# A change to a kernel

A Trainium2 kernel in Tile. Each change is traced through the code before it is run; then its result is given, and at the end why.

## The inputs

From the reference program:

~~~python
D_MODEL = 1024
BATCH = 1
SEQ = 1024
DEPTH = 2
GRID_W = 64
CTX_LEN = 256
N_GROUPS = 4
GROUP_W = D_MODEL // N_GROUPS
HEAD_DIM = 64
N_HEADS = GROUP_W // HEAD_DIM
NA_WIN_ROWS = 8
NA_WIN_COLS = 16
SGU_CHUNK = 128
DIFF_QK_DIM = HEAD_DIM // 2
ROPE_BASE = 10000.0
D_FF = 4 * D_MODEL
Q_BLOCK = 128
EPS = 1e-6
COL_FOURIER = 0
COL_NA = GROUP_W
COL_SGU = 4 * GROUP_W
COL_DIFF = 6 * GROUP_W
D_IN = 9 * GROUP_W
kernel_name = "hymba_style_fourier_na_sgu_diffattn_dit"
_drawn_inputs = setup_inputs
def setup_inputs(seed: int = 0) -> dict:
    key = jax.random.key(seed)
    ks = jax.random.split(key, 24)
    f32 = jnp.float32
    def nrm(k, shape, s):
        return jax.random.normal(k, shape, f32) * s
    return {
        "x": nrm(ks[0], (BATCH, SEQ, D_MODEL), 1.0),
        "c": nrm(ks[1], (BATCH, D_MODEL), 1.0),
        "ctx": nrm(ks[2], (BATCH, CTX_LEN, D_MODEL), 1.0),
        "c_ctx": nrm(ks[3], (D_MODEL,), 1.0),
        "ada_w": nrm(ks[4], (DEPTH, D_MODEL, 6 * D_MODEL), 0.5 * D_MODEL ** -0.5),
        "ada_b": nrm(ks[5], (DEPTH, 6 * D_MODEL), 0.01),
        "norm1_g": 1.0 + nrm(ks[6], (DEPTH, D_MODEL), 0.02),
        "norm2_g": 1.0 + nrm(ks[7], (DEPTH, D_MODEL), 0.02),
        "w_in": nrm(ks[8], (DEPTH, D_MODEL, D_IN), D_MODEL ** -0.5),
        "w_out": nrm(ks[9], (DEPTH, D_MODEL, D_MODEL), D_MODEL ** -0.5),
        "na_rpb": nrm(ks[10], (DEPTH, N_HEADS, 2 * NA_WIN_ROWS - 1, 2 * NA_WIN_COLS - 1), 0.1),
        "sgu_ln_g": 1.0 + nrm(ks[11], (DEPTH, GROUP_W), 0.02),
        "sgu_ln_b": nrm(ks[12], (DEPTH, GROUP_W), 0.02),
        "sgu_w": nrm(ks[13], (DEPTH, N_HEADS, SGU_CHUNK, SGU_CHUNK), SGU_CHUNK ** -0.5),
        "sgu_b": 1.0 + nrm(ks[14], (DEPTH, N_HEADS, SGU_CHUNK), 0.02),
        "diff_lq1": nrm(ks[15], (DEPTH, DIFF_QK_DIM), 0.1),
        "diff_lk1": nrm(ks[16], (DEPTH, DIFF_QK_DIM), 0.1),
        "diff_lq2": nrm(ks[17], (DEPTH, DIFF_QK_DIM), 0.1),
        "diff_lk2": nrm(ks[18], (DEPTH, DIFF_QK_DIM), 0.1),
        "diff_subln_g": 1.0 + nrm(ks[19], (DEPTH, HEAD_DIM), 0.02),
        "w_ff1": nrm(ks[20], (DEPTH, D_MODEL, D_FF), D_MODEL ** -0.5),
        "w_ff2": nrm(ks[21], (DEPTH, D_FF, D_MODEL), D_FF ** -0.5),
        "final_g": 1.0 + nrm(ks[22], (D_MODEL,), 0.02),
    }
def setup_inputs(seed=0):
    import zlib
    import numpy as np
    out = dict(_drawn_inputs(seed))
    spreads = {}
    factors = {'norm1_g': 8.0,
     'norm2_g': 4.533,
     'na_rpb': 41.314,
     'sgu_ln_g': 8.0,
     'sgu_ln_b': 8.0,
     'sgu_b': 8.0,
     'diff_lq1': 8.0,
     'diff_lk1': 8.0,
     'diff_lq2': 8.0,
     'diff_lk2': 8.0,
     'diff_subln_g': 64.0,
     'final_g': 8.069}
    for name, (base, spread) in spreads.items():
        noise = np.random.default_rng([zlib.crc32(name.encode()), seed]).standard_normal(out[name].shape)
        drawn = base * np.exp(spread * noise) if base else spread * noise
        out[name] = __import__('jax').numpy.asarray(drawn.astype(out[name].dtype))
    for name, factor in factors.items():
        out[name] = (out[name] * factor).astype(out[name].dtype)
    return out
~~~

## The kernel

This version passes the check below. Parts that the changes do not touch are left out, as marked.

~~~python
# ... lines 1 to 4 stand in the diff
import concourse.tile as tile
from concourse import mybir
from concourse._compat import with_exitstack
F32 = mybir.dt.float32
F32R = mybir.dt.float32r
I32 = mybir.dt.int32
ACTF = mybir.ActivationFunctionType
ALU = mybir.AluOpType
AX = mybir.AxisListType.X
PSUM = bass.MemoryType.PSUM
DRAM = bass.MemoryType.DRAM
P = 128
D = 1024
KT = 8
NX = 1024
NC = 256
NT = NX + NC
DEPTH = 2
EPS = 1e-6
GELU_A = 0.044715
# ... lines 25 to 46 stand in the diff
        return tp.tile(list(shape), dt, tag="t2k", name=name)
    def f2k(name, dt=F32, shape=(P, 512)):
        return tp.tile(list(shape), dt, tag="f2k", bufs=4, name=name)
    def acc(name="acc"):
        return pp.tile([P, 512], F32, tag="acc", bufs=2, name=name)
    def pvp(name="pv"):
        return pp.tile([P, 512], F32, tag="pv", bufs=1, name=name)
    def trp(name="tr"):
        return pp.tile([P, 512], F32, tag="tr", bufs=2, name=name)
    def sps(name="s"):
        return pp.tile([P, 512], F32, tag="s", bufs=3, name=name)
    ident = perm.tile([P, P], F32, name="ident")
    dma(out=ident, in_=T["ident"])
    swap = perm.tile([P, P], F32, name="swap")
    dma(out=swap, in_=T["swap"])
    ones = perm.tile([P, 2], F32, name="ones")
    V.memset(ones, 1.0)
    bones = perm.tile([P, 2], F32, name="bones")
    dma(out=bones, in_=T["bones"])
    def rsqrt(src, n, scale, name, eps=EPS):
        a = sp.tile([P, n], F32, tag=f"rs_a{n}", name="rs_a")
        y = sp.tile([P, n], F32, tag=f"rs_y{n}", name=name)
        u = sp.tile([P, n], F32, tag=f"rs_u{n}", name="rs_u")
        if eps == 0.0 and scale == 1.0:
            a = src
        else:
            V.tensor_scalar(out=a, in0=src, scalar1=scale, scalar2=eps, op0=ALU.mult, op1=ALU.add)
        V.tensor_scalar(out=y.bitcast(I32), in0=a.bitcast(I32), scalar1=-0.5,
                        scalar2=1597463007.0, op0=ALU.mult, op1=ALU.add)
        for _ in range(3):
            V.scalar_tensor_tensor(out=u, in0=y, scalar=-0.5, in1=y, op0=ALU.mult, op1=ALU.mult)
            V.tensor_tensor(out=u, in0=u, in1=a, op=ALU.mult)
            V.scalar_tensor_tensor(out=y, in0=u, scalar=1.5, in1=y, op0=ALU.add, op1=ALU.mult)
        return y
    def split(raw, hi, lo, eng=None):
        act(out=hi, in_=raw, func=ACTF.Copy)
        (eng or G).tensor_tensor(out=lo, in0=raw, in1=f(hi), op=ALU.subtract)
    def load_w(src, shape):
        raw = wp.tile(shape, F32, tag="wr", bufs=2, name="wr")
        hi = wp.tile(shape, F32R, tag="wh", bufs=2, name="wh")
        lo = wp.tile(shape, F32R, tag="wl", bufs=2, name="wl")
        dma(out=raw, in_=src)
        split(raw, hi, lo)
        return hi, lo
    def mm3(ps, wh, wl, rh, rl, ks, first=True, last=True):
        n = len(ks)
        for i, k in enumerate(ks):
            mm(ps, wh(k), rh(k), start=first and i == 0, stop=False)
            mm(ps, wh(k), rl(k), start=False, stop=False)
            mm(ps, wl(k), rh(k), start=False, stop=last and i == n - 1)
    def new_h(i, name):
        n = BLK[i][1]
        return (hp.tile([P, KT, n], F32R, tag=f"hh{i}", name=f"{name}h{i}"),
                hp.tile([P, KT, n], F32R, tag=f"hl{i}", name=f"{name}l{i}"))
    def inv_rms(x, n):
        ac = t2k("nacc")
        for k in range(KT):
            if k == 0:
                act(out=ac[:, :n], in_=x[:, 0, :], func=ACTF.Square)
            else:
                sq = t2k("nsq")
                act(out=sq[:, :n], in_=x[:, k, :], func=ACTF.Square)
                V.tensor_tensor(out=ac[:, :n], in0=ac[:, :n], in1=sq[:, :n], op=ALU.add)
# ... lines 110 to 115 left out
        for j in range(nt):
            mm(rb[:, j * P:(j + 1) * P], r[:, j:j + 1].to_broadcast([P, P]), ident, start=True, stop=True)
# ... lines 118 to 131 left out
    sc = perm.tile([P, KT, 2], F32, name="sc")
    dma(out=cT, in_=T["cT"])
    act(out=sc, in_=cT, func=ACTF.Tanh, scale=0.5)
    V.scalar_tensor_tensor(out=sc, in0=sc, scalar=1.0, in1=cT, op0=ALU.add, op1=ALU.mult)
    V.tensor_scalar(out=sc, in0=sc, scalar1=0.5, scalar2=None, op0=ALU.mult)
    scs = perm.tile([P, KT, 4], F32R, name="scs")
    act(out=scs[:, :, 0:2], in_=sc, func=ACTF.Copy)
    V.tensor_tensor(out=scs[:, :, 2:4], in0=sc, in1=f(scs[:, :, 0:2]), op=ALU.subtract)
    hot = perm.tile([P, 2, 2], F32, name="hot")
# ... lines 141 to 143 left out
    fold = perm.tile([4, 2], F32, name="fold")
    dma(out=fold, in_=T["fold"])
    adas = []
    for l in range(DEPTH):
        m = perm.tile([P, 48, 2], F32, name=f"ada{l}")
        b = perm.tile([P, 48], F32, name=f"adab{l}")
        g1 = perm.tile([P, KT], F32, name=f"n1g{l}")
        g2 = perm.tile([P, KT], F32, name=f"n2g{l}")
        dma(out=b, in_=T["ada_b"][l])
        dma(out=g1, in_=T["norm1_g"][l])
        dma(out=g2, in_=T["norm2_g"][l])
        adas.append((m, b, g1, g2))
    def ada_done(l, n, ps, rows, comb):
        m, b, _, _ = adas[l]
        row = f2k("adar")
        act(out=row[0:rows, :], in_=ps[0:rows, :], func=ACTF.Copy)
        tr = acc("adat")
        for j in range(4):
            mm(tr[:, 2 * j:2 * j + 2], row[0:rows, j * P:(j + 1) * P], comb, start=True, stop=True)
        V.tensor_tensor(out=m[:, 4 * n:4 * n + 4, :], in0=tr[:, 0:8].rearrange("p (j s) -> p j s", s=2),
                        in1=b[:, 4 * n:4 * n + 4].unsqueeze(2).to_broadcast([P, 4, 2]), op=ALU.add)
    def ada_first(n, tag):
        ps = acc("ada")
        wt = hp.tile([P, KT, 512], F32, tag=tag, name="adaw")
# ... lines 168 to 171 left out
        ada_done(0, n, ps, 2, ident[0:2, 0:2])
    def ada_slow(l, n):
        a = [f2k("aa") for _ in range(2)]
        for k in range(KT):
            raw = f2k("ar")
            dma(out=raw, in_=T["ada_w"][l, n, :, k, :])
            for z in range(2):
                if k == 0:
                    V.tensor_scalar(out=a[z], in0=raw, scalar1=sc[:, k, z:z + 1], scalar2=None, op0=ALU.mult)
                else:
                    V.scalar_tensor_tensor(out=a[z], in0=raw, scalar=sc[:, k, z:z + 1], in1=a[z],
                                           op0=ALU.mult, op1=ALU.add)
        return a
    def ada_sum(l, n, a):
# ... lines 186 to 188 left out
        ada_done(l, n, ps, 2, ident[0:2, 0:2])
    def ada_chunk(l, n):
        ps = acc("ada")
        for q in range(4):
            wh, wl = load_w(T["ada_w"][l, n, :, 2 * q:2 * q + 2, :], [P, 2, 512])
            for k in range(2):
                kk = 2 * q + k
                mm(ps[0:4, :], scs[:, kk, :], wh[:, k, :], start=kk == 0, stop=False)
                mm(ps[0:4, :], scs[:, kk, :], wl[:, k, :], start=False, stop=kk == KT - 1)
        ada_done(l, n, ps, 4, fold)
        yield 3.5
    def ada_scale(l, which):
        m, _, g1, g2 = adas[l]
        g = (g1, g2)[which]
        A = perm.tile([P, KT, 2], F32, name=f"A{l}{which}")
        o = 8 if which == 0 else 32
        V.scalar_tensor_tensor(out=A, in0=m[:, o:o + 8, :], scalar=1.0,
                               in1=g.unsqueeze(2).to_broadcast([P, KT, 2]), op0=ALU.add, op1=ALU.mult)
        return A
# ... lines 208 to 226 stand in the diff
        blocks_k = [0, 1, 2]
        def proj(mt, blocks, evac):
            wh, wl = load_w(T["w_inm"][l, mt], [P, KT, P])
            for i in blocks:
                n = BLK[i][1]
                ps = acc("pj")
                mm3(ps[:, :n], lambda k: wh[:, k, :], lambda k: wl[:, k, :],
                    lambda k: h[i][0][:, k, :], lambda k: h[i][1][:, k, :], range(KT))
                evac(i, ps[:, :n], n)
                yield 0.0102 * n
        def proj_v(g, ntt, evac):
            w = [load_w(T["w_inv"][l, g, q], [P, 4, 256]) for q in range(2)]
            for t0 in range(0, ntt, 2):
                ps = acc("pv")
                for t in (t0, t0 + 1):
                    i = min(t // 4, 2)
                    o = t * P - BLK[i][0]
                    pt = ps[:, (t - t0) * 256:(t - t0 + 1) * 256]
                    for k in range(KT):
                        wh, wl = w[k // 4]
                        a, b = h[i][0][:, k, o:o + P], h[i][1][:, k, o:o + P]
                        mm(pt, a, wh[:, k % 4, :], start=k == 0, stop=False)
                        mm(pt, a, wl[:, k % 4, :], start=False, stop=False)
                        mm(pt, b, wh[:, k % 4, :], start=False, stop=k == KT - 1)
                evac(t0, ps.rearrange("p (t c) -> p t c", t=2))
                yield 5.2
        return proj, proj_v
    def put_y(l, yd, ch0, nch, c0, n, hi, lo):
        dma(out=yd[0, ch0:ch0 + nch, c0:c0 + n], in_=f(hi))
        dma(out=yd[1, ch0:ch0 + nch, c0:c0 + n], in_=f(lo))
    def fourier(l, proj, bpool, yd):
        last = l == DEPTH - 1
        for mt in range(2):
            a = bpool.tile([P, NT], F32, tag="fs", bufs=3, name="aT")
# ... lines 261 to 263 left out
            yield from proj(mt, [0, 1] if last else [0, 1, 2], evac)
            bd = f2k("bd")
            dma(out=bd[:, 0:256], in_=T["bdcs"])
            bcos, bsin = bd[:, 0:P], bd[:, P:256]
            if not last:
                fourier_ctx(mt, a[:, NX:NT], bcos, bsin, yd, l)
                yield 2.0
            e = f2k("fe")
            o = f2k("fo")
            rev = a[:, 513:1024][:, ::-1]
            V.tensor_tensor(out=e[:, 1:512], in0=a[:, 1:512], in1=rev, op=ALU.add)
# ... lines 275 to 277 left out
            m2 = sp.tile([P, 2], F32, tag="m2", name="m2")
            V.tensor_reduce(out=m2, in_=e.rearrange("p (n t) -> p t n", t=2), axis=AX, op=ALU.add)
            m3 = sp.tile([P, 2], F32, tag="m3", name="m3")
            V.tensor_tensor(out=m3[:, 0:1], in0=m2[:, 0:1], in1=m2[:, 1:2], op=ALU.subtract)
            V.tensor_tensor(out=m3[:, 0:1], in0=m3[:, 0:1], in1=a[:, 512:513], op=ALU.add)
# ... lines 283 to 286 left out
            mid = sp.tile([P, 1], F32, tag="mid", name="mid")
            V.tensor_scalar(out=mid, in0=pm[:, 0:1], scalar1=1.0 / 256, scalar2=None, op0=ALU.mult)
            rr = f2k("rr", F32R)
# ... lines 290 to 292 left out
            alt = f2k("alt")
            dma(out=alt[0:1, :], in_=T["alt"])
            ah, al = f2k("alth", F32R), f2k("altl", F32R)
            split(alt[0:1, :], ah[0:1, :], al[0:1, :], V)
            t1 = None
            for which, (src, m) in enumerate(((e, bcos), (o, bsin))):
# ... lines 299 to 301 left out
                fc = bpool.tile([P, 2, 512], F32R, tag="fs", bufs=3, name="fc")
# ... lines 303 to 340 left out
        V.tensor_tensor(out=e[:, 1:128], in0=a[:, 1:128], in1=rev, op=ALU.add)
        V.tensor_copy(out=e[:, 0:1], in_=a[:, 0:1])
        V.tensor_tensor(out=o[:, 1:128], in0=a[:, 1:128], in1=rev, op=ALU.subtract)
# ... lines 344 to 351 left out
        V.tensor_tensor(out=lo[:, 0:256], in0=pc[:, 0:256], in1=f(hi)[:, 0:256], op=ALU.subtract)
        act(out=hi[0:1, 256:384], in_=pc[0:1, 256:384], func=ACTF.Copy)
        V.tensor_tensor(out=lo[0:1, 256:384], in0=pc[0:1, 256:384], in1=f(hi)[0:1, 256:384], op=ALU.subtract)
# ... lines 355 to 366 left out
        V.tensor_tensor(out=yl[:, 0:256], in0=ps[:, 0:256], in1=f(yh)[:, 0:256], op=ALU.subtract)
# ... lines 368 to 371 left out
        V.scalar_tensor_tensor(out=q[:, :n], in0=q[:, :n], scalar=1.0 / GELU_A, in1=ps, op0=ALU.add, op1=ALU.mult)
        act(out=q[:, :n], in_=q[:, :n], func=ACTF.Tanh, scale=GELU_A * GELU_B)
        u = f2k(name)
        V.scalar_tensor_tensor(out=u[:, :n], in0=q[:, :n], scalar=1.0, in1=ps, op0=ALU.add, op1=ALU.mult)
        return u
    def sgu(l, proj, proj_v, bpool, yd):
        last = l == DEPTH - 1
# ... lines 379 to 384 left out
        dma(out=sw, in_=T["sgu_w"][l])
# ... lines 386 to 388 left out
        dma(out=lg, in_=T["sgu_ln_g"][l:l + 1, :].to_broadcast([P, 256]))
        dma(out=lb, in_=T["sgu_ln_b"][l:l + 1, :].to_broadcast([P, 256]))
        vn = [bpool.tile([P, 5, 256], F32, tag="fs", bufs=3, name="vn") for _ in range(2)]
        def evac_v(t0, ps):
            u = gelu2(ps.rearrange("p t c -> p (t c)"), 512, "gv").rearrange("p (t c) -> p t c", t=2)
            st = sp.tile([P, 2, 6], F32, tag="bst", name="bst")
# ... lines 395 to 412 left out
        def evac_u(mt):
            def ev(i, ps, n):
# ... lines 415 to 431 left out
                put_y(l, yd, 512 + mt * P, P, BLK[i][0], n, hi[:, :n], lo[:, :n])
            return ev
        for mt in range(2):
            yield from proj(6 + mt, [0, 1] if last else [0, 1, 2], evac_u(mt))
    SC = 32.0 ** -0.5
    BP = [None]
    def evac_vtok(dst, t2k):
        def ev(t0, ps):
            for j in range(2):
                v = t2k("vt", F32R)
                vv = v.rearrange("p (h z d) -> p h z d", h=4, z=2)
                s = ps[:, j, :].rearrange("p (h d) -> p h d", h=4)
                act(out=vv[:, :, 0, :], in_=s, func=ACTF.Copy)
                V.tensor_tensor(out=vv[:, :, 1, :], in0=s, in1=f(vv[:, :, 0, :]), op=ALU.subtract)
                t = t0 + j
                dma(out=dst[t * P:(t + 1) * P].rearrange("t h c -> t (h c)"), in_=f(v))
        return ev
    def diff_scratch(l):
        return dram([2, 256, NT], f"dq{l}"), dram([2, 256, NT], f"dk{l}"), dram([NT, 4, P], f"dv{l}")
    def diff_proj(l, proj, mt, dq, dk):
        last = l == DEPTH - 1
        def evac(dst, isq):
            def ev(i, ps, n):
                o = BLK[i][0]
                if i == 2:
                    hi = f2k("dh", F32R)
                    lo = f2k("dl", F32R)
                    c = SC if isq else 1.0
                    act(out=hi[:, :n], in_=ps, func=ACTF.Copy, scale=c)
                    V.scalar_tensor_tensor(out=lo[:, :n], in0=ps, scalar=c, in1=f(hi)[:, :n],
                                           op0=ALU.mult, op1=ALU.subtract)
                else:
                    raw = f2k("draw")
                    act(out=raw, in_=ps, func=ACTF.Copy)
                    cs = [f2k("cs") for _ in range(2)]
                    for z in range(2):
                        dma(out=cs[z], in_=T["rope"][0 if isq else 1, i, :, z, :])
                    pr = acc("dsw")
                    mm(pr, swap, raw, start=True, stop=True)
                    G.tensor_tensor(out=raw, in0=raw, in1=cs[0], op=ALU.mult)
                    V.tensor_tensor(out=cs[1], in0=pr, in1=cs[1], op=ALU.mult)
                    V.tensor_tensor(out=raw, in0=raw, in1=cs[1], op=ALU.add)
                    hi = f2k("dh", F32R)
                    lo = f2k("dl", F32R)
                    split(raw, hi, lo, V)
                dma(out=dst[0, mt * P:(mt + 1) * P, o:o + n], in_=f(hi)[:, :n])
                dma(out=dst[1, mt * P:(mt + 1) * P, o:o + n], in_=f(lo)[:, :n])
            return ev
        yield from proj(10 + mt, [0, 1, 2], evac(dk, False))
        yield from proj(8 + mt, [0, 1] if last else [0, 1, 2], evac(dq, True))
    def lam_of(l):
# ... lines 483 to 489 left out
        V.tensor_tensor(out=pr, in0=wv[:, :, 0, :], in1=wv[:, :, 1, :], op=ALU.mult)
        s = sp.tile([P, 2], F32, tag="lams", name="lams")
        V.tensor_reduce(out=s, in_=pr, axis=AX, op=ALU.add)
        act(out=s, in_=s, func=ACTF.Exp)
        nl = perm.tile([P, 1], F32, name=f"nlam{l}")
        V.tensor_tensor(out=nl, in0=s[:, 1:2], in1=s[:, 0:1], op=ALU.subtract)
        V.tensor_scalar(out=nl, in0=nl, scalar1=lam_init, scalar2=None, op0=ALU.subtract)
        gd = perm.tile([P, 1], F32, name=f"dg{l}")
        for e in range(2):
            dma(out=gd[64 * e:64 * e + 64, :], in_=T["diff_subln_g"][l])
        V.tensor_scalar(out=gd, in0=gd, scalar1=1.0 - lam_init, scalar2=None, op0=ALU.mult)
        return nl, gd
    def pt_pair():
        return (BP[0].tile([P, 512], F32R, tag="pth", bufs=3, name="pth"),
                BP[0].tile([P, 512], F32R, tag="ptl", bufs=3, name="ptl"))
    def transposes(srcs, dst=None):
# ... lines 506 to 512 stand in the diff
        return h, lo
    def row_stats(n, tag):
        return sp.tile([P, n], F32, tag=tag, name=tag)
    def rep_rows(t, hl, r0, nrow, c0, n):
        b = t[hl, r0:r0 + nrow, c0:c0 + n]
        return bass.AP(tensor=b.tensor, offset=b.offset, ap=[[0, 2], [NT, nrow], [1, n]])
    def both_parts(t, r0, nrow, c0, n):
        b = t[0, r0:r0 + nrow, c0:c0 + n]
        return bass.AP(tensor=b.tensor, offset=b.offset, ap=[[256 * NT, 2], [NT, nrow], [1, n]])
    def diff_attn(l, dq, dk, dv, bpool, yd, nl, gd):
        last = l == DEPTH - 1
        blks = [0, 1] if last else [0, 1, 2]
        ntt = 8 if last else 10
        def unit(qs, ks, qo, kcs, s1):
            E = []
            nk = len(kcs)
            sm = row_stats(2 * nk, f"sm{nk}").rearrange("p (a c) -> p a c", a=2)
            for a in range(2):
                e = bpool.tile([P, NT], F32, tag="e", bufs=4, name="e")
                mx = row_stats(nk, f"mx{nk}")
                pss = []
                for ci, (c0, n) in enumerate(kcs):
# ... lines 535 to 537 left out
                    pss.append(ps)
                nm = row_stats(1, "nm")
                V.tensor_reduce(out=nm, in_=mx, axis=AX, op=ALU.max, negate=True)
                for ci, (c0, n) in enumerate(kcs):
                    act(out=e[:, c0:c0 + n], in_=pss[ci][:, :n], func=ACTF.Exp, bias=nm, accum_out=sm[:, a, ci:ci + 1])
                E.append(e)
            r = row_stats(2, "dr")
            V.tensor_reduce(out=s1, in_=sm, axis=AX, op=ALU.add)
            V.reciprocal(out=r[:, 1:2], in_=s1[:, 1:2])
            V.tensor_scalar(out=r[:, 1:2], in0=r[:, 1:2], scalar1=s1[:, 0:1], scalar2=nl, op0=ALU.mult, op1=ALU.mult)
            c0 = kcs[0][0]
            c1 = kcs[-1][0] + kcs[-1][1]
            V.scalar_tensor_tensor(out=E[1][:, c0:c1], in0=E[1][:, c0:c1], scalar=r[:, 1:2], in1=E[0][:, c0:c1],
                                   op0=ALU.mult, op1=ALU.add)
            return E[1]
        ob = s1 = None
        for hd in range(4):
            par = hd % 2
            if par == 0:
                ob = bpool.tile([P, NT], F32, tag="o", name="o")
                s1 = sp.tile([P, 10, 2, 2], F32, tag="s1", name="s1")
            ks = []
            for a in range(2):
                r0 = hd * 64 + a * 32
                k = bpool.tile([P, NT], F32R, tag="st", bufs=4, name="dks")
                for z in range(2):
                    dma(out=f(k)[64 * z:64 * z + 64, :], in_=rep_rows(dk, z, r0, 32, 0, NT))
                ks.append(k)
            vd = bpool.tile([P, 10, P], F32R, tag="st", bufs=4, name="dvs")
            dma(out=f(vd), in_=dv[:, hd, :].rearrange("(t p) e -> p t e", p=P))
            for i in blks:
                o, n = BLK[i]
                qs = []
                for a in range(2):
                    r0 = hd * 64 + a * 32
                    q = bpool.tile([P, 512], F32R, tag="q", bufs=4, name="dqs")
                    for z in range(2):
                        dma(out=f(q)[64 * z:64 * z + 64, :n], in_=both_parts(dq, r0, 32, o, n))
                    qs.append(q)
# ... lines 577 to 629 left out
    def na_proj(l, proj, proj_v, nq, nk, nv):
        last = l == DEPTH - 1
        yield from proj_v(0, 10, evac_vtok(nv, f2k))
        def evac(mt, dst, isq):
            def ev(i, ps, n):
                o = BLK[i][0]
                hi = f2k("nh", F32R)
                lo = f2k("nl", F32R)
                c = 0.125 if isq else 1.0
                if isq and i < 2:
                    src = ps.rearrange("p (j c q) -> p c j q", j=8, c=4)[:, :, :, ::-1]
                    dh = hi.rearrange("p (c j q) -> p c j q", c=4, j=8)
                    dl = lo.rearrange("p (c j q) -> p c j q", c=4, j=8)
                    for c4 in range(4):
                        act(out=dh[:, c4], in_=src[:, c4], func=ACTF.Copy, scale=c)
                        V.scalar_tensor_tensor(out=dl[:, c4], in0=src[:, c4], scalar=c, in1=f(dh[:, c4]),
                                               op0=ALU.mult, op1=ALU.subtract)
                else:
                    act(out=hi[:, :n], in_=ps, func=ACTF.Copy, scale=c)
                    V.scalar_tensor_tensor(out=lo[:, :n], in0=ps, scalar=c, in1=f(hi)[:, :n],
                                           op0=ALU.mult, op1=ALU.subtract)
                dma(out=dst[0, mt * P:(mt + 1) * P, o:o + n], in_=f(hi)[:, :n])
                dma(out=dst[1, mt * P:(mt + 1) * P, o:o + n], in_=f(lo)[:, :n])
            return ev
        for mt in range(2):
            yield from proj(2 + mt, [0, 1] if last else [0, 1, 2], evac(mt, nq, True))
            yield from proj(4 + mt, [0, 1, 2], evac(mt, nk, False))
# ... lines 657 to 665 left out
        V.tensor_tensor(out=yl3, in0=src, in1=f(yh3), op=ALU.subtract)
        return yh, yl
    def na_attn(l, nq, nk, nv, bpool, yd):
        last = l == DEPTH - 1
# ... lines 670 to 674 left out
        dma(out=padd.rearrange("h r c -> (h r) c"), in_=pad_s)
# ... lines 676 to 680 left out
        for hd in range(4):
# ... lines 682 to 698 left out
            for j in range(8):
                base = padd[hd, 7 - j:23 - j, :]
# ... lines 701 to 714 left out
            for c in range(4):
# ... lines 716 to 733 left out
                for half in range(2):
                    V.tensor_tensor_reduce(out=E[:, half, 0:384], in0=sl[half],
                                           in1=bt[half][:, VAR[c]].rearrange("p a b -> p (a b)"), scale=1.0,
                                           scalar=mc[:, half:half + 1], op0=ALU.add, op1=ALU.max,
                                           accum_out=m[:, half:half + 1])
# ... lines 739 to 741 left out
                for half in range(2):
                    act(out=E[:, half, 384:640], in_=pc[:, half * 256:(half + 1) * 256], func=ACTF.Exp,
                        bias=nm[:, half:half + 1], accum_out=sm[:, half, 0:1])
                    act(out=E[:, half, 0:384], in_=E[:, half, 0:384], func=ACTF.Exp,
                        bias=nm[:, half:half + 1], accum_out=sm[:, half, 1:2])
                r = row_stats(2, "nrr")
                V.tensor_tensor(out=r, in0=sm[:, :, 0], in1=sm[:, :, 1], op=ALU.add)
# ... lines 749 to 752 left out
                PTh, PTl = (bpool.tile([P, NT], F32R, tag="st", bufs=4, name="npt") for _ in range(2))
# ... lines 754 to 765 left out
                for z, y in enumerate(na_out(pso, rs, True)):
                    dma(out=yd[z, 256 + hd * 64:256 + hd * 64 + 64, 0:NX].rearrange("d (r c) -> d r c", c=64)
# ... lines 768 to 770 left out
            if not last:
                pc = acc("nsc")
                E = bpool.tile([P, 2, 640], F32, tag="e", bufs=4, name="ne")
# ... lines 774 to 781 left out
                for t in range(2):
                    act(out=E[:, t, 0:256], in_=pc[:, t * 256:(t + 1) * 256], func=ACTF.Exp, bias=nm[:, t:t + 1],
                        accum_out=sm[:, t:t + 1])
# ... lines 785 to 796 left out
                    mm(dst, vc[:, t, 64:128], H[:, sl_], start=False, stop=t == 1)
                yh, yl = na_out(pso, rs, False)
                put_y(l, yd, 256 + hd * 64, 64, NX, NC, yh[rs, 0:256], yl[rs, 0:256])
    fg = perm.tile([P, KT], F32, name="fg")
    dma(out=fg, in_=T["final_g"])
    def final(xt, o, n):
        rb = inv_rms(xt, n)
        for k in range(KT):
            u = t2k("ou")
            V.tensor_tensor(out=u, in0=xt[:, k, :], in1=rb, op=ALU.mult)
# ... lines 807 to 813 stand in the diff
    def load_x(i):
        for z in range(2):
            dma(out=x[i][:, 4 * z:4 * z + 4, :], in_=T["xin"][:, 4 * z:4 * z + 4, BLK[i][0]:BLK[i][0] + BLK[i][1]])
    for n in (2, 3, 0, 1):
        ada_first(n, ("hh0", "hl0", "hh1", "hl1")[n])
        if n == 3:
            load_x(0)
    load_x(1)
    load_x(2)
    A1 = ada_scale(0, 0)
    h = [norm(x[i], i, A1, adas[0][0][:, 0:8, :]) for i in range(3)]
# ... lines 825 to 847 stand in the diff
        x = [None] * 3
        hn = [None] * 3
        A2 = ada_scale(l, 1)
        for i in (0, 2, 1):
            if i in blocks:
                x[i] = new_x(i, dpl)
        for grp in groups:
            y = {}
            for i in grp:
                o, n = BLK[i]
                yh, yl = new_h(i, "y")
                for z, t in enumerate((yh, yl)):
                    for kk in range(4):
                        dma(out=f(t)[:, 2 * kk:2 * kk + 2, :],
                            in_=yd[z, 256 * kk:256 * kk + 256, o:o + n].rearrange("(k p) t -> p k t", p=P))
                y[i] = (yh, yl)
            for mt in range(KT):
                wh, wl = load_w(T["w_out"][l, mt], [P, KT, P])
                for i in grp:
# ... lines 867 to 873 left out
                    V.scalar_tensor_tensor(out=x[i][:, mt, :], in0=ps[:, :n], scalar=m[:, 16 + mt, s:s + 1],
                                           in1=xo[:, :n], op0=ALU.mult, op1=ALU.add)
# ... lines 876 to 887 left out
        def ff2(c, mp, blks, hh, hl):
            w = load_w(T["w_ff2"][l, c, mp], [P, 2, 4, P])
            for e in range(2):
                mt = 2 * mp + e
                for i in blks:
# ... lines 893 to 897 left out
                    V.scalar_tensor_tensor(out=x[i][:, mt, :], in0=ps[:, :n], scalar=m[:, 40 + mt, s:s + 1],
                                           in1=x[i][:, mt, :], op0=ALU.mult, op1=ALU.add)
        first_order = [[0], [1]] if last else [[0, 2], [1]]
        for c in range(8):
            hh = dpl.tile([P, 4, NT], F32R, tag="hidh", name="hidh")
            hl = dpl.tile([P, 4, NT], F32R, tag="hidl", name="hidl")
# ... lines 904 to 909 left out
            else:
                if not last and c < 7:
# ... lines 912 to 915 left out
                if not last and c < 7:
                    ada_sum(l + 1, 2 * c - 2, a_)
            if c < 7:
                if not last and c > 0:
# ... lines 920 to 922 left out
                if not last and c > 0:
                    ada_sum(l + 1, 2 * c - 1, a_)
            else:
                h = [None] * 3
                if not last:
                    A1 = ada_scale(l + 1, 0)
                for i in blocks:
                    o, n = BLK[i]
                    for mp in range(4):
                        ff2(c, mp, [i], hh, hl)
                    if last:
                        final(x[i], o, n)
                        continue
# ... lines 936 to 941 stand in the diff
    c = {}
    c["ident"] = np.eye(P, dtype=np.float32)
    c["fold"] = np.concatenate([np.eye(2), np.eye(2)]).astype(np.float32)
    c["swap"] = np.eye(P, dtype=np.float32)[np.arange(P) ^ 8]
    c["bones"] = np.kron(np.eye(2), np.ones((64, 1))).astype(np.float32)
    k = np.arange(64)
    a = 2 * np.pi * ((k[:, None] * k[None, :]) % 64) / 64
    bc = np.kron(np.eye(2), np.cos(a))
    bs = np.kron(np.eye(2), np.sin(a))
    c["bdcs"] = np.concatenate([bc, bs], 1).astype(np.float32)
    n = np.arange(512)
    a = 2 * np.pi * ((n[:, None] * n[None, :]) % 1024) / 1024
    t = np.stack([np.cos(a), np.sin(a)]) / 256
    c["trig"] = np.ascontiguousarray(t.reshape(2, 2, 2, P, 512).transpose(0, 1, 3, 2, 4)).astype(np.float32)
    c["alt"] = ((-1.0) ** n / 256).astype(np.float32)[None]
    n = np.arange(128)
    k = np.arange(256)
# ... lines 959 to 964 left out
    tok = np.arange(NX)
    inv = np.float32(10000.0) ** (-np.arange(8, dtype=np.float32) / np.float32(8))
# ... lines 967 to 969 left out
    ch = np.arange(P)
    ax, pr, fr = (ch // 16) % 2, (ch // 8) % 2, ch % 8
    ct = cos[:, ax, fr].T
    st = sin[:, ax, fr].T * np.where(pr == 0, -1.0, 1.0).astype(np.float32)[:, None]
    sc = np.float32(32.0 ** -0.5)
    r = np.stack([np.stack([ct * sc, st * sc]), np.stack([ct, st])])
    r = r.reshape(2, 2, P, 2, 512).transpose(0, 3, 2, 1, 4)
    c["rope"] = np.ascontiguousarray(r).astype(np.float32)
    mk = np.zeros((2, P, 3, 12, 32), np.float32)
    for half in range(2):
        for v, (kc0, qc0) in enumerate(((0, 0), (8, 16), (32, 48))):
            qr = half * 8 + np.arange(8)
            qc = qc0 + np.arange(16)
            kr = half * 4 + np.arange(12)
            kc = kc0 + np.arange(32)
# ... lines 985 to 990 left out
            mk[half, :, v] = np.where(ok, 0.0, NEG).reshape(P, 12, 32)
    c["mask"] = mk
    return c
def kernel(**inputs):
    import numpy as np
    import concourse.bacc as _bacc
    import concourse.tile as _tile
    from concourse import mybir as _mybir
    from concourse.bass_utils import run_bass_kernel_spmd as _run
    def con(a):
        return np.ascontiguousarray(a)
    I = {k: np.asarray(v) for k, v in inputs.items()}
    A = dict(_constants())
    xt = np.concatenate([I["x"][0], I["ctx"][0]], 0)
    A["xin"] = con(xt.T.reshape(KT, P, NT).transpose(1, 0, 2))
    A["cT"] = con(np.concatenate([I["c"], I["c_ctx"][None]], 0).T.reshape(KT, P, 2).transpose(1, 0, 2))
    A["ada_w"] = con(I["ada_w"].reshape(DEPTH, KT, P, 12, 512).transpose(0, 3, 2, 1, 4))
    A["ada_b"] = con(I["ada_b"].reshape(DEPTH, 48, P).transpose(0, 2, 1))
    for nm in ("norm1_g", "norm2_g"):
        A[nm] = con(I[nm].reshape(DEPTH, KT, P).transpose(0, 2, 1))
    A["final_g"] = con(I["final_g"].reshape(KT, P).T)
    w = I["w_in"]
    cols = [w[:, :, 128 * i:128 * i + 128] for i in (0, 1, 2, 3, 4, 5, 8, 9, 12, 13, 14, 15)]
    A["w_inm"] = con(np.stack(cols, 1).reshape(DEPTH, 12, KT, P, P).transpose(0, 1, 3, 2, 4))
    cols = [w[:, :, c:c + 256] for c in (768, 1280, 2048)]
    A["w_inv"] = con(np.stack(cols, 1).reshape(DEPTH, 3, 2, 4, P, 256).transpose(0, 1, 2, 4, 3, 5))
# ... lines 1017 to 1029 left out
    T = {k: nc.dram_tensor(f"in_{k}", v.shape, _mybir.dt.from_np(v.dtype), kind="ExternalInput").ap()
# ... lines 1031 to 1037 left out
~~~

## The check

Each version is built for the chip and then run in the instruction-level simulator with its race detector on. The run must end, and the outputs must be finite and agree with the reference within bounds. A version can fail by a data race, a semaphore race, a deadlock, NaN or inf, wrong values, a read of memory that it has not written, or a refusal by the build. The simulator fills memory that was never written with NaN and refuses most reads of bytes that still belong to an earlier tile. Tile gives a tile its slot at its first write; tiles of one tag take their slots in the order in which the code first writes them, while other ready work may be reordered; a deadlock over slots is found when the kernel is built.

## Change 1, to the kernel above

~~~diff
--- before.py
+++ after.py
@@ -1,4 +1,4 @@
-import itertools
+import heapq
 import math
 from contextlib import ExitStack
 import concourse.bass as bass
@@ -25,22 +25,246 @@
 GELU_B = math.sqrt(2.0 / math.pi)
 BLK = [(0, 512), (512, 512), (1024, 256)]
 NEG = -1.0e30
-FILL = (11, 9.5)
+class Plan:
+    LAT = 0.13
+    def __init__(self, tc):
+        self.tc, self.nc = tc, tc.nc
+        self.rank = 0
+        self.ops = []
+        self.done = 0
+        self.hist = {}
+        self.tiles = {}
+        self.tags = {}
+        self.masks = {}
+        self.free = {}
+        self.idle = []
+        self.dma_free = 0.0
+    def pool(self, pool):
+        plan = self
+        class Pool:
+            @staticmethod
+            def tile(shape, dt, tag=None, bufs=None, name=None):
+                kw = {} if bufs is None else {"bufs": bufs}
+                if tag is not None:
+                    kw["tag"] = tag
+                t = pool.tile(shape, dt, name=name, **kw)
+                n = bufs if bufs is not None else pool.bufs
+                key = (pool.name, pool.id, tag if tag is not None else t.tensor.name)
+                plan.tiles[t.tensor.name] = [key, 0, None, 0.0, [], t.space == DRAM]
+                q = plan.tags.setdefault(key, [n, [], 0, 0.0])
+                q[1].append(t.tensor.name)
+                return t
+        return Pool
+    def mask(self, a):
+        if a.space == PSUM:
+            return 1
+        key = (a.tensor.name, a.offset, a.ap)
+        m = self.masks.get(key)
+        if m is not None:
+            return m
+        import numpy as np
+        dims = list(a.ap)
+        size = 1
+        for n in a.tensor.shape:
+            size *= n
+        if a.space == DRAM:
+            quads, off, gran = [0], a.offset, 64
+        else:
+            width = size // a.tensor.shape[0]
+            (_, n), dims = dims[0], dims[1:]
+            p0, off = divmod(a.offset, width)
+            quads = range(p0 // 32, (p0 + n - 1) // 32 + 1)
+            gran = max(1, width // 128)
+            size = width
+        idx = np.array([off])
+        for st, n in dims:
+            if st and n > 1:
+                idx = (idx[:, None] + st * np.arange(n)[None, :]).reshape(-1)
+                if n > 64 or len(idx) > 4096:
+                    idx = np.unique(idx // gran) * gran if st == 1 else idx
+        part = 0
+        for g in np.unique(idx // gran).tolist():
+            part |= 1 << g
+        w = size // gran + 1
+        m = 0
+        for q in quads:
+            m |= part << (q * w)
+        self.masks[key] = m
+        return m
+    def engine(self, name):
+        plan, eng = self, getattr(self.nc, name)
+        class Engine:
+            def __getattr__(self, method):
+                fn = getattr(eng, method)
+                def record(*args, **kw):
+                    plan.add(name, method, fn, args, kw)
+                return record
+        return Engine()
+    def add(self, eng, method, fn, args, kw):
+        outs = [kw[k] for k in ("out", "accum_out") if kw.get(k) is not None]
+        ins = [v for k, v in kw.items() if k not in ("out", "accum_out") and isinstance(v, bass.AP)]
+        rest = list(args)
+        if not outs or method in ("matmul", "transpose"):
+            outs.append(rest.pop(0))
+        ins += [v for v in rest if isinstance(v, bass.AP)]
+        i = len(self.ops)
+        deps = set()
+        used = []
+        for aps, w in ((outs, True), (ins, False)):
+            for a in aps:
+                name = a.tensor.name
+                if name not in self.tiles:
+                    continue
+                t = self.tiles[name]
+                if name not in used:
+                    used.append(name)
+                    t[1] += 1
+                m = self.mask(a)
+                h = self.hist.setdefault(name, [])
+                for j, hm, hw in h:
+                    if (w or hw) and hm & m and j != i:
+                        deps.add(j)
+                if w:
+                    h[:] = [e for e in h if e[1] & ~m]
+                h.append((i, m, w))
+        self.ops.append([eng, fn, args, kw, deps, used, self.rank, self.cost(eng, method, outs, ins, kw), 0.0, method])
+    def cost(self, eng, method, outs, ins, kw):
+        def width(a):
+            n = 1
+            for _, k in a.ap[1:]:
+                n *= k
+            return n
+        n = max(width(a) for a in outs + ins)
+        if eng == "tensor":
+            n = width(outs[0])
+            c = 1 if ins[0].dtype == F32R else 2 if method == "transpose" else 4
+            return max(n, 64) * c / 2400.0
+        if eng == "sync":
+            b = 4
+            for _, k in outs[0].ap:
+                b *= k
+            return b
+        if eng == "scalar":
+            return 0.053 + n / 1200.0 + (0.15 if kw.get("accum_out") is not None else 0.0)
+        if eng == "vector":
+            return 0.065 + n / 960.0
+        return 0.1 + n / 470.0
+    def flush(self):
+        ops, base = self.ops, self.done
+        n = len(ops)
+        left, succ, ready = {}, {}, {}
+        tiles, tags = self.tiles, self.tags
+        waiting = {}
+        engines = ("tensor", "vector", "scalar", "gpsimd", "sync")
+        future = {e: [] for e in engines}
+        avail = {e: [] for e in engines}
+        def allocate(key):
+            q = tags[key]
+            while q[2] < q[0] and q[1]:
+                t = q[1].pop(0)
+                q[2] += 1
+                tiles[t][2] = q[3]
+                for i in waiting.pop(t, ()):
+                    settle(i, q[3])
+        def settle(i, t):
+            ready[i] = max(ready[i], t)
+            left[i] -= 1
+            if left[i] == 0:
+                heapq.heappush(future[ops[i][0]], (ready[i], i))
+        pend = {}
+        for i in range(base, n):
+            for t in ops[i][5]:
+                pend[t] = pend.get(t, 0) + 1
+        def release(t):
+            q = tags[tiles[t][0]]
+            if q[1]:
+                q[2] -= 1
+                q[3] = max(q[3], tiles[t][3])
+                allocate(tiles[t][0])
+            else:
+                self.idle.append(t)
+        idle, self.idle = self.idle, []
+        for t in idle:
+            if t not in pend:
+                release(t)
+        for key in tags:
+            allocate(key)
+        for i in range(base, n):
+            o = ops[i]
+            left[i] = 1
+            ready[i] = 0.0
+            for j in o[4]:
+                if j >= base:
+                    left[i] += 1
+                    succ.setdefault(j, []).append(i)
+                else:
+                    ready[i] = max(ready[i], ops[j][8])
+            for t in o[5]:
+                if tiles[t][2] is None:
+                    left[i] += 1
+                    waiting.setdefault(t, []).append(i)
+                else:
+                    ready[i] = max(ready[i], tiles[t][2])
+            settle(i, 0.0)
+        order = []
+        while len(order) < n - base:
+            best = None
+            for e in engines:
+                f = self.free.get(e, 0.0)
+                if avail[e]:
+                    s = f
+                elif future[e]:
+                    s = max(f, future[e][0][0])
+                else:
+                    continue
+                if best is None or s < best[0]:
+                    best = (s, e)
+            s, e = best
+            while future[e] and future[e][0][0] <= s:
+                _, i = heapq.heappop(future[e])
+                heapq.heappush(avail[e], (ops[i][6], i))
+            _, i = heapq.heappop(avail[e])
+            o = ops[i]
+            if e == "sync":
+                self.free[e] = s + 0.06
+                self.dma_free = max(self.dma_free, s) + max(0.3, o[7] / 180e3)
+                end = self.dma_free + 1.9
+            else:
+                end = s + o[7]
+                self.free[e] = end
+            o[8] = end + self.LAT
+            order.append(i)
+            for k in succ.get(i, ()):
+                settle(k, end if e == "tensor" and ops[k][0] == "tensor" else o[8])
+            for t in o[5]:
+                pend[t] -= 1
+                tl = tiles[t]
+                tl[3] = max(tl[3], o[8])
+                if pend[t] == 0:
+                    release(t)
+        for i in order:
+            o = ops[i]
+            ins = o[1](*o[2], **o[3])
+            self.tc.keep_in_program_order(ins)
+            o[1] = o[2] = o[3] = None
+        self.done = n
 @with_exitstack
 def backbone(ctx: ExitStack, tc: tile.TileContext, T: dict, out: bass.AP):
     nc = tc.nc
-    perm = ctx.enter_context(tc.tile_pool(name="perm", bufs=1))
-    wp = ctx.enter_context(tc.tile_pool(name="wp", bufs=1))
-    tp = ctx.enter_context(tc.tile_pool(name="tp", bufs=4))
-    sp = ctx.enter_context(tc.tile_pool(name="sp", bufs=2))
-    hp = ctx.enter_context(tc.tile_pool(name="hp", bufs=1))
-    dp = ctx.enter_context(tc.tile_pool(name="dp", bufs=1, space=DRAM))
-    pp = ctx.enter_context(tc.tile_pool(name="pp", bufs=2, space=PSUM))
-    mm = nc.tensor.matmul
-    act = nc.scalar.activation
-    V = nc.vector
-    G = nc.gpsimd
-    dma = nc.sync.dma_start
+    S = Plan(tc)
+    perm = S.pool(ctx.enter_context(tc.tile_pool(name="perm", bufs=1)))
+    wp = S.pool(ctx.enter_context(tc.tile_pool(name="wp", bufs=1)))
+    tp = S.pool(ctx.enter_context(tc.tile_pool(name="tp", bufs=4)))
+    sp = S.pool(ctx.enter_context(tc.tile_pool(name="sp", bufs=2)))
+    hp = S.pool(ctx.enter_context(tc.tile_pool(name="hp", bufs=1)))
+    dp = S.pool(ctx.enter_context(tc.tile_pool(name="dp", bufs=1, space=DRAM)))
+    pp = S.pool(ctx.enter_context(tc.tile_pool(name="pp", bufs=2, space=PSUM)))
+    PE = S.engine("tensor")
+    mm = PE.matmul
+    act = S.engine("scalar").activation
+    V = S.engine("vector")
+    G = S.engine("gpsimd")
+    dma = S.engine("sync").dma_start
     def f(t):
         return t.bitcast(F32)
     def t2k(name, dt=F32, shape=(P, 512)):
@@ -208,19 +432,12 @@
     def dram(shape, name):
         return dp.tile(shape, F32, name=name)
     xd = dram([P, KT, NX], "xd")
-    def drain(g):
-        for _ in g:
-            pass
-    def mix(main, filler, rate):
-        due = 0.0
-        for u in main:
-            due += u * rate
-            while due > 0:
-                c = next(filler, None)
-                if c is None:
-                    break
-                due -= c
-        drain(filler)
+    def run(rank, *gens):
+        S.rank = rank
+        for g in gens:
+            for _ in g:
+                pass
+        S.rank = 0
     def projections(l, h, bpool):
         last = l == DEPTH - 1
         blocks_q = [0, 1] if last else [0, 1, 2]
@@ -506,7 +723,7 @@
         w = len(srcs) * P
         tr = trp("tp")
         for j, s in enumerate(srcs):
-            nc.tensor.transpose(tr[:, j * P:(j + 1) * P], s, ident)
+            PE.transpose(tr[:, j * P:(j + 1) * P], s, ident)
         h, lo = dst or pt_pair()
         act(out=h[:, :w], in_=tr[:, :w], func=ACTF.Copy)
         V.tensor_tensor(out=lo[:, :w], in0=tr[:, :w], in1=f(h)[:, :w], op=ALU.subtract)
@@ -807,7 +1024,7 @@
             act(out=u, in_=u, func=ACTF.Identity, scale=fg[:, k:k + 1])
             dma(out=out[:, k, o:o + n], in_=u)
     pool_d = tc.tile_pool(name="dpool0", bufs=1)
-    dpl = pool_d.__enter__()
+    dpl = S.pool(pool_d.__enter__())
     def new_x(i, dpl):
         return dpl.tile([P, KT, BLK[i][1]], F32, tag=f"x{i}", name=f"x{i}")
     x = [new_x(i, dpl) for i in range(3)]
@@ -825,23 +1042,26 @@
     for l in range(DEPTH):
         last = l == DEPTH - 1
         m = adas[l][0]
+        S.flush()
         pool_d.__exit__(None, None, None)
         yd = dram([2, D, NT], f"yd{l}")
-        with tc.tile_pool(name=f"bpool{l}", bufs=1) as bpool:
+        with tc.tile_pool(name=f"bpool{l}", bufs=1) as bpool_:
+            bpool = S.pool(bpool_)
             proj, proj_v = projections(l, h, bpool)
             BP[0] = bpool
             nl, gd = lam_of(l)
             dq, dk, dv = diff_scratch(l)
             nq, nk, nv = na_scratch(l)
-            drain(proj_v(2, 10, evac_vtok(dv, f2k)))
-            drain(diff_proj(l, proj, 0, dq, dk))
-            fill = [diff_proj(l, proj, 1, dq, dk), fourier(l, proj, bpool, yd), sgu(l, proj, proj_v, bpool, yd),
-                    na_proj(l, proj, proj_v, nq, nk, nv)]
-            mix(diff_attn(l, dq, dk, dv, bpool, yd, nl, gd), itertools.chain(*fill), FILL[0] if not last else FILL[1])
-            fill = [ada_chunk(0, n) for n in range(4, 12)] if l == 0 else []
-            mix(na_attn(l, nq, nk, nv, bpool, yd), itertools.chain(*fill), 1.6)
+            run(0, proj_v(2, 10, evac_vtok(dv, f2k)), diff_proj(l, proj, 0, dq, dk))
+            run(2, diff_proj(l, proj, 1, dq, dk), fourier(l, proj, bpool, yd), sgu(l, proj, proj_v, bpool, yd),
+                na_proj(l, proj, proj_v, nq, nk, nv))
+            run(1, diff_attn(l, dq, dk, dv, bpool, yd, nl, gd))
+            run(3, na_attn(l, nq, nk, nv, bpool, yd))
+            if l == 0:
+                run(4, *(ada_chunk(0, n) for n in range(4, 12)))
+            S.flush()
         pool_d = tc.tile_pool(name=f"dpool{l + 1}", bufs=1)
-        dpl = pool_d.__enter__()
+        dpl = S.pool(pool_d.__enter__())
         blocks = [0, 1] if last else [0, 1, 2]
         groups = [[0], [1]] if last else [[0, 2], [1]]
         x_in = xd if last else T["xin"]
@@ -936,6 +1156,7 @@
                     if i < 2:
                         dma(out=xd[:, :, o:o + n], in_=x[i])
                     h[i] = norm(x[i], i, A1, adas[l + 1][0][:, 0:8, :])
+    S.flush()
     pool_d.__exit__(None, None, None)
 def _constants():
     import numpy as np
~~~

### Trace

1. Hunks in diff order.
 - Import: `itertools` becomes `heapq`.
 - `FILL` gives way to class `Plan`, which records engine calls, tiles and dependencies, list-schedules them and emits them in `flush`.
 - Pool and engine names become wrappers over the same pools. Tags, bufs and shapes are unchanged.
 - `drain`/`mix` become `run(rank, ...)`.
 - `transposes` goes through `PE`.
 - `dpl` is wrapped.
 - The layer loop calls all rank-2 projections before `diff_attn`, then `na_attn`, then `ada_chunk`, with flushes around pools.
 - A last `S.flush()` precedes the final pool exit.

2. Are operands classified rightly? `outs` takes `out` and `accum_out`, otherwise `rest.pop(0)`.
 - `mm(ps, wh(k), rh(k), start=...)` has no `out`, so `ps` is the write and the other two are reads.
 - `V.memset(ones, 1.0)` makes `ones` the write.
 - `act(..., bias=nm, accum_out=sm[...])` gives two writes, and the bias is a read through the keyword scan.
 - Reads count only if `isinstance(v, bass.AP)`. Whole tiles such as `in1=cT` must therefore be APs. The wrapper asks a tile for `t.tensor.name` and `t.space`, and `mask` asks the same of sliced operands, which is consistent with one type. Whether it is one, and whether `a.ap` can be hashed in `key`, is builder behaviour that the printed lines do not settle.

3. Can a dependency be lost in `mask`?
 - PSUM returns 1, so whole tiles conflict.
 - SBUF: `p0, off = divmod(a.offset, width)`, with quadrants from the partition count. For `sm[:, a, ci:ci+1]` with width 6, gran is 1 and the bit is exact. For `[P, 512]`, gran is 4, so neighbours share bits and only extra edges arise.
 - Reversed `a[:, 513:1024][:, ::-1]` has a negative step from its own offset, so it marks the same granules.
 - Rounding happens only in a step-1 dimension. For `yd` reads the dims are `[NT,128],[128*NT,2],[1,512]`, step 1 last, so nothing is lost.
 - `both_parts` and `rep_rows` keep `b.tensor`, so their name matches the DRAM tile.
 - bitcasts are all 4-byte, so offsets stay in equal units.

4. Does pruning drop an edge? `h[:] = [e for e in h if e[1] & ~m]` removes entries inside the write's mask. The new op already has them in `deps`, since `w` makes every overlapping entry a dependency. Any later access to those bits meets the new writer, so order holds by transitivity. An in-place op such as `y` in `rsqrt` takes the write pass first and so collects old writers and readers. Closed.

5. Is the emitted order topological? `left[i]` starts at 1, adds one per unfinished dependency and per unallocated tile, and the trailing `settle(i, 0.0)` removes the initial 1. An op enters `future` only at zero. Dependencies below `base` were emitted by an earlier flush. Every engine's instruction order follows one global order, so in-order queues cannot wait in a ring.

6. Slots: first, middle and last trips on tag `f2k`, 4 slots. Tiles 1 to 4 are allocated at once. Tile 5 waits until one tile's `pend` reaches 0, when `release` lowers `q[2]` and `allocate` pops it. All accesses of the released tile precede tile 5's first write in `order`. The last tiles find `q[1]` empty and go to `idle`. Tile's first-write allocation therefore never sees more than 4 live.

7. In `fourier` there is `bd`, `e`, `o`, `rr`, then `alt`, `ah`, `al`: more than 4 names. The loop products of `(e, bcos)` and `(o, bsin)` go to `fc` on tag `fs`, where aT plus two `fc` make 3. If those products need no `ah`, they run first and free `bd`, `e`, `o`. The passing version must rely on the same freedom, and `flush` also picks any ready op, with FIFO by `tile()` call matching first-write order here. The accumulating lines are left out.

8. What of a tile that is created but never used? `rsqrt` makes `a = sp.tile(... tag=f"rs_a{n}")` and then, when `eps == 0.0 and scale == 1.0`, sets `a = src`. Such a tile is popped by `allocate`, raises `q[2]`, never appears in `used`, and is never released. Two leaks fill that tag (`sp` has bufs 2). A later `rsqrt` of the same `n` with a real `a` would then leave `best` as None and stop the build at `s, e = best`.
 - The calls with eps 0 are in left-out lines. `inv_rms` loops `for j in range(nt)` with 4 or 2 columns.
 - `diff_attn` sets `ntt = 8 if last else 10` and `s1` as `[P, 10, 2, 2]`, which suggests a width of 16 or 20, a tag of its own in which nobody waits.
 - A per-block call of width 4 would collide. This stays a risk, not a finding.

9. Flush boundaries: could a tile be released and used after the flush? Release needs a later tile of the same tag already made. `h` on `hh0` is the newest of its tag at the top flush, so it goes to `idle`. In the next flush it is in `pend` and is skipped. `y`, then `hn`, then the next `h` are made in use order. `perm` tiles have keys of their own.

10. Pool lifetimes: `S.flush()` stands before `pool_d.__exit__`, inside the `bpool` with, and before the last exit. No recorded op is emitted into a closed pool.

11. Reordered program: `diff_attn` heads 2 and 3 read `dq`/`dk` rows from 128 up, written by `diff_proj(l, proj, 1, ...)`, which is recorded earlier. Heads 0 and 1 use the mt 0 run at rank 0. `na_attn` follows `na_proj`. `ada_chunk(0, 4..11)` precedes `ada_scale(0, 1)` and column 16+mt of `m`. The `xd` writes are emitted by an earlier flush, so layer 1's reads come after the writes.

12. Arithmetic and space: operands, dtypes and pools are the same. Accumulation groups sit in one PSUM tile with write-after-write edges, so `start` stays first, and the Trainium skill's PSUM page says matmuls complete in program order.

13. Weighing: no certain fault appears in the printed lines. The riskiest remaining item is the leaked `rs_a` slot, followed by builder attributes (`pool.id`, hashable `a.ap`, `keep_in_program_order`). The riskiest new access is a recycled slot's first write, closed by `if pend[t] == 0: release(t)`. The forecast is a pass, with a refusal or a stalled build as the alternatives.

Verdict before the run: it passes the check (chance of passing: 74 in 100).

### Result

The version passed the check.

## Why change 1 passed

A near version deadlocked:

~~~text
DeadlockException: Deadlock detected!
Tile bt_1857 (needed by I-2240, InstDMACopy from kernel.py::238) is waiting for a slot of tag 'hh2' of pool 'hp' (bufs=1); all of that tag's slots are held by hh2_163.
Tile vt_500 (needed by I-2408, InstActivation from kernel.py::238) is waiting for a slot of tag 'f2k' of pool 'tp' (bufs=4); all of that tag's slots are held by vt_494, vt_495, vt_497, vt_498.
Tile pv_505 (needed by I-2461, InstMatmult from kernel.py::238) is waiting for a slot of tag 'acc' of pool 'pp' (bufs=2); all of that tag's slots are held by pv_499, pv_502.
If the tiles on a line above must be live at the same time, raise bufs= for their tag or give some of them another tag.
[cut]
~~~

From that version to this one:

~~~diff
--- before.py
+++ after.py
@@ -38,4 +38,5 @@
         self.masks = {}
         self.free = {}
+        self.idle = []
         self.dma_free = 0.0
     def pool(self, pool):
@@ -171,11 +172,22 @@
             if left[i] == 0:
                 heapq.heappush(future[ops[i][0]], (ready[i], i))
+        pend = {}
+        for i in range(base, n):
+            for t in ops[i][5]:
+                pend[t] = pend.get(t, 0) + 1
+        def release(t):
+            q = tags[tiles[t][0]]
+            if q[1]:
+                q[2] -= 1
+                q[3] = max(q[3], tiles[t][3])
+                allocate(tiles[t][0])
+            else:
+                self.idle.append(t)
+        idle, self.idle = self.idle, []
+        for t in idle:
+            if t not in pend:
+                release(t)
         for key in tags:
             allocate(key)
-        pend = {}
-        for i in range(base, n):
-            o = ops[i]
-            for t in o[5]:
-                pend[t] = pend.get(t, 0) + 1
         for i in range(base, n):
             o = ops[i]
@@ -230,8 +242,5 @@
                 tl[3] = max(tl[3], o[8])
                 if pend[t] == 0:
-                    q = tags[tl[0]]
-                    q[2] -= 1
-                    q[3] = max(q[3], tl[3])
-                    allocate(tl[0])
+                    release(t)
         for i in order:
             o = ops[i]
@@ -1045,7 +1054,7 @@
             nq, nk, nv = na_scratch(l)
             run(0, proj_v(2, 10, evac_vtok(dv, f2k)), diff_proj(l, proj, 0, dq, dk))
-            run(1, diff_attn(l, dq, dk, dv, bpool, yd, nl, gd))
             run(2, diff_proj(l, proj, 1, dq, dk), fourier(l, proj, bpool, yd), sgu(l, proj, proj_v, bpool, yd),
                 na_proj(l, proj, proj_v, nq, nk, nv))
+            run(1, diff_attn(l, dq, dk, dv, bpool, yd, nl, gd))
             run(3, na_attn(l, nq, nk, nv, bpool, yd))
             if l == 0:
~~~

The easiest place to break is a slot whose tile outlives a flush. `norm` writes `h` before the top `S.flush()`, while `projections` reads it in the next one. `pend` counts only that flush's operations, so it reaches 0 too early.

The near version then ran `q[2] -= 1` unconditionally. The next flush's first `allocate` saw tag `hh2` (bufs=1) as free, so bt's load could be emitted ahead of reads of `hh2_163`. The message shows this: `bt_1857`, needed by DMA I-2240, waits on `hh2_163`.

The other two lines likely complete the ring. I-2461 waits for an `acc` slot. Those slots are held by tiles whose evacuation I-2408 waits for `f2k`. The `f2k` holders need stores, likely queued behind I-2240 by `keep_in_program_order`.

Here `release` frees a slot only under `if q[1]:`; otherwise `self.idle.append(t)` keeps it. At its start the next flush frees it only `if t not in pend`. At the top flush no younger `hh2` tile exists, so `h` stays counted until its last read. The diff also moves `run(1, diff_attn(...))` behind the rank-2 run, so that heads 2 and 3 are recorded after `diff_proj(l, proj, 1, dq, dk)` writes the `dq` and `dk` rows they read; that mends another fault, not the slot that the message names. The rule, from code and message: a slot may be handed on only after the last use in the whole program. Tile found the ring while building, so nothing reached a chip.

The trace in hindsight. Step 9 decided it: `idle` and `pend` hold `h` across the flush.

False: step 5, "so in-order queues cannot wait in a ring". The near version has the same emission loop and deadlocked; one global order stops rings only if slot accounting is right too. Step 13, "closed by `if pend[t] == 0: release(t)`", is loose rather than false: the near version had the same test, and it is the `if q[1]:` branch inside `release`, with `self.idle.append(t)`, that closes it.

Steps 7 and 8 rest on left-out lines. The pass settles that this build meets no stall from `f2k` order or leaked `rs_a` slots, and that `pool.id`, hashable `a.ap` and `keep_in_program_order` work. The `rs_a` branch that would leak a slot remains in the passing code; whether any call takes it stands in left-out lines.

To carry over. When a kernel plans slots itself in several flushes, check for every tile used after a flush that its slot is not counted free when that flush's uses run out, above all for a one-slot tag shared with a later tile.
